# A change to a kernel

A Trainium2 kernel in raw Bass for eight cores. Each change is traced through the code before it is run; then its result is given, and at the end why.

## The inputs

From the reference program:

~~~python
D_MODEL = 1024
BATCH = 4
SEQ = 8192
DEPTH = 1
CHUNK = 64
MIX_WIDTH = D_MODEL
CONV_WIDTH = MIX_WIDTH // 2
CONV_GROUPS = 8
CONV_K = 3
GMLP_WIDTH = MIX_WIDTH - CONV_WIDTH
GMLP_HEADS = 8
GMLP_HEAD_DIM = GMLP_WIDTH // GMLP_HEADS
GMLP_BLOCK = 128
D_FF = 4 * D_MODEL
IN_PROJ = 3 * CONV_WIDTH + 2 * GMLP_WIDTH
EPS = 1e-6
kernel_name = "hybrid_conv_gmlp_parallel_block"
def setup_inputs(seed: int = 0) -> dict:
    key = jax.random.key(seed)
    ks = jax.random.split(key, 16)
    f32 = jnp.float32
    nrm = lambda k, shape, scale: (jax.random.normal(k, shape, f32) * scale)
    return {
        "x": jax.random.normal(ks[0], (BATCH, SEQ, D_MODEL), f32),
        "norm1_g": 1.0 + nrm(ks[1], (DEPTH, D_MODEL), 0.02),
        "w_in": nrm(ks[2], (DEPTH, D_MODEL, IN_PROJ), D_MODEL ** -0.5),
        "conv_w": nrm(ks[3], (DEPTH, CONV_WIDTH, CONV_K), CONV_K ** -0.5),
        "gmlp_ln_g": 1.0 + nrm(ks[4], (DEPTH, GMLP_WIDTH), 0.02),
        "gmlp_ln_b": nrm(ks[5], (DEPTH, GMLP_WIDTH), 0.02),
        "gmlp_ws": nrm(ks[6], (DEPTH, GMLP_HEADS, GMLP_BLOCK, GMLP_BLOCK), GMLP_BLOCK ** -0.5),
        "gmlp_bs": 1.0 + nrm(ks[7], (DEPTH, GMLP_HEADS, GMLP_BLOCK), 0.02),
        "out_norm_conv_g": 1.0 + nrm(ks[8], (DEPTH, CONV_WIDTH), 0.02),
        "out_norm_gmlp_g": 1.0 + nrm(ks[9], (DEPTH, GMLP_WIDTH), 0.02),
        "w_out": nrm(ks[10], (DEPTH, MIX_WIDTH, D_MODEL), MIX_WIDTH ** -0.5),
        "norm2_g": 1.0 + nrm(ks[11], (DEPTH, D_MODEL), 0.02),
        "w_up": nrm(ks[12], (DEPTH, D_MODEL, D_FF), D_MODEL ** -0.5),
        "w_down": nrm(ks[13], (DEPTH, D_FF, D_MODEL), D_FF ** -0.5),
        "final_g": 1.0 + nrm(ks[14], (D_MODEL,), 0.02),
    }
~~~

## The kernel

This version passes the check below. Parts that the changes do not touch are left out, as marked.

~~~python
import contextlib
import random
import numpy as np
import concourse.bass as bass
import concourse.mybir as mybir
from concourse.bass_utils import run_bass_kernel_spmd
F32 = mybir.dt.float32
BF16 = mybir.dt.bfloat16
F16 = mybir.dt.float16
ALU = mybir.AluOpType
AF = mybir.ActivationFunctionType
NCORES = 8
D = 1024
SEQ = 8192
BATCH = 4
TOK = SEQ * BATCH // NCORES
MT = 512
NMT = TOK // MT
NGRP = NMT // 2
# ... lines 20 to 22 left out
KB = 1024
ENGS = ("pe", "act", "dve", "pool", "sp")
DMA_FIRST, DMA_LAT = 2.3, {"sp": 2.0, "act": 2.0, "pool": 3.5}
class Op:
    __slots__ = ("eng", "fn", "dma_key", "deps", "needs_inc", "sem", "semval", "waits", "idx", "occ", "dur",
# ... lines 28 to 32 left out
        self.ops, self.left, self.phys = [], 0, None
# ... lines 34 to 36 left out
    def keys(self):
        return [("ps", id(self))]
class Late:
    def __init__(self, bank, fn):
        self.bank, self.fn = bank, fn
    def rearrange(self, *a, **k):
        return Late(self.bank, lambda t: self.fn(t).rearrange(*a, **k))
    def ap(self):
        return self.fn(self.bank.phys)
def real(x):
    return x.ap() if isinstance(x, Late) else x
class Queues:
    def __init__(self, rate=310e3):
        self.rate, self.t, self.work = rate, DMA_FIRST, {"sp": [], "pool": []}
    def drain(self, work, until):
        t, end = self.t, {"sp": self.t, "pool": self.t}
        a, b = work["sp"], work["pool"]
        while (a or b) and t < until:
            heads = [q[0] for q in (a, b) if q]
            total = sum(h[1] for h in heads)
            step = min(min(h[0] / h[1] for h in heads) * total / self.rate, until - t)
# ... lines 58 to 65 left out
    def issue(self, eng, t, nbytes, weight):
# ... lines 67 to 69 left out
        self.work[eng].append([float(nbytes), weight])
        return self.drain({q: [list(x) for x in w] for q, w in self.work.items()}, 1e9)[eng] + DMA_LAT[eng]
class Sched:
    def __init__(self):
# ... lines 74 to 81 stand in the diff
        op.occ = occ
        op.dur = occ + 0.09 if dur is None else dur
        op.key, op.fixed = op.idx if key is None else key, key is not None
        op.banks = banks
        op.opens = None
        for b in banks:
            if not b.ops:
                op.opens = b
            b.ops.append(op)
            b.left += 1
# ... lines 92 to 116 stand in the diff
        draws = [{op: rnd.choice((0.0, 0.0, 1.0)) * rnd.uniform(1.0, 6.0) for op in dmas} for _ in range(6)]
        best = None
        for t in range(tries + 1):
# ... lines 120 to 141 left out
        for o, deps in best[2]:
# ... lines 143 to 147 left out
    def replay(self, order, late, lat=0.12):
        t_free = {e: 0.0 for e in ENGS}
        queues, cold, end = Queues(), 3.4, 0.0
        for o in order:
# ... lines 152 to 155 left out
            occ = o.occ
# ... lines 157 to 209 left out
    def place(self, ops, phys, lat=0.12):
# ... lines 211 to 282 left out
    def resolve(self):
        keys = []
        for op in self.ops:
            op.waits = [d for d in op.deps if not (d.eng == "pe" and op.eng == "pe")]
# ... lines 287 to 304 left out
    def emit(self, eng, e):
        waited = {}
        for op in self.by_eng[eng]:
            best = {}
            for d in op.waits:
                k = id(d.sem)
                if d.semval > best.get(k, (None, 0))[1]:
                    best[k] = (d.sem, d.semval)
            for k, (sem, val) in best.items():
                if waited.get(k, 0) >= val:
# ... lines 315 to 322 left out
class Arena:
    def __init__(self, nc, base):
        self.nc, self.base = nc, base
    def buf(self, name, off, shape, dt):
        esz = 4 if dt == F32 else 2
        n = int(np.prod(shape))
        t = self.nc.alloc_sbuf_tensor_at(name, [128] + list(shape), dt, offset=self.base + off)
        return Buf(t, off, n * esz // shape[0])
# ... lines 331 to 335 left out
    def keys(self, i=0, n=1):
        a = self.off + i * self.stride
        b = self.off + (i + n) * self.stride
        return [("sb", p) for p in range(a // KB, (b + KB - 1) // KB)]
def build_program():
    nc = bass.Bass("TRN2", target_bir_lowering=False)
# ... lines 342 to 348 stand in the diff
    wst_d = din("wst", [128, 8, 128])
    wv_d = din("wv", [128, 8, 512])
    wcxb_d = din("wcxb", [4, 128, 8 * 3 * 128])
    wu_d = din("wu", [128, 8, 512])
# ... lines 353 to 362 stand in the diff
        ar = Arena(nc, base)
        PS = [es.enter_context(nc.psum_tensor(f"PS{i}", [128, MT], F32)) for i in range(8)]
        PRM = ar.buf("PRM", 0, [NPRM], F32)
        ONESD = ar.buf("ONESD", 256, [128], BF16)
        ONESE = ar.buf("ONESE", 512, [128], BF16)
        ONE1 = ar.buf("ONE1", 768, [64], F16)
        SMALL = ar.buf("SMALL", 1 * KB, [64], F32)
        BIAS = ar.buf("BIAS", 2 * KB, [4, 128], F32)
# ... lines 371 to 405 stand in the diff
        CH = YB[:, 2, 0:4 * HW].rearrange("p (c j) -> p c j", c=4)
        ZH = YB[:, 3, 0:4 * HW].rearrange("p (c j) -> p c j", c=4)
        HQ = [ar.buf("HQ0", (o + 68) * KB, [8, HW], BF16), ar.buf("HQ1", (o + 69) * KB, [8, HW], F16)]
# ... lines 409 to 412 left out
        G1, G2, GF, GCONV, GGM, GLN, BLN, CW = 0, 8, 16, 24, 28, 32, 36, 40
        CONST, ONES = [("const",)], [("const0",)]
        def pcol(b, k):
            return PRM[:, b + k:b + k + 1]
        rot = {}
        def nxt(name, n):
            v = rot.get(name, 0)
            rot[name] = (v + 1) % n
            return v
        banks = []
        def bank8():
            return Bank(banks)
        def pe(bank, mms, reads):
            def fn(e):
                ins = None
                for (o_, l, r, st, sp) in mms:
                    ins = e.matmul(real(o_), lhsT=l, rhs=r, start=st, stop=sp, skip_group_check=True)
                return ins
            occ = sum(max(r.shape[-1], 64) for (_o, _l, r, _s, _p) in mms) / 2370.0
            S.add("pe", fn, reads=reads, writes=bank.keys(), occ=occ, dur=occ + 0.2, banks=[bank])
        def act(out, in_, func, reads, writes, n=MT, **kw):
            aps = sum(1 for v in kw.values() if not isinstance(v, (int, float)))
            S.add("act", lambda e: e.activation(out=out, in_=real(in_), func=func, **kw), reads=reads, writes=writes,
                  occ=(n / 1.2 + 100 + 70 * aps) / 1000, dur=(n / 1.2 + 290 + 70 * aps) / 1000,
                  banks=[in_.bank] if isinstance(in_, Late) else [])
        def dve(fn, reads, writes, n=MT, rate=1, src=None):
            S.add("dve", fn, reads=reads, writes=writes, occ=(n / rate + 90) / 960,
                  dur=(n / rate + 237) / 960, banks=[src.bank] if isinstance(src, Late) else [])
        def tt(out, in0, in1, op, reads, writes, n=MT, rate=1):
            dve(lambda e: e.tensor_tensor(out=out, in0=real(in0), in1=in1, op=op), reads, writes, n, rate, in0)
        def stt(out, in0, scalar, in1, op0, op1, reads, writes, n=MT):
            dve(lambda e: e.scalar_tensor_tensor(out=out, in0=real(in0), scalar=scalar, in1=in1, op0=op0, op1=op1),
                reads, writes, n + 53, 1, in0)
        def scale(ap, col, keys, n):
            dve(lambda e: e.tensor_scalar(out=ap, in0=ap, scalar1=col, scalar2=None, op0=ALU.mult), keys + CONST,
                keys, n, 4)
        def dma(eng, out, in_, reads, writes, dkey, nbytes, key=None, margin=0.5, packet=1.0):
            S.add(eng, lambda e: e.dma_start(out=out, in_=in_), reads=reads, writes=writes, dma_key=dkey,
                  nbytes=nbytes, occ=0.6 if eng == "sp" else 1.0, key=key, margin=margin, packet=packet)
        def rstd(out_ap, bank, n, writes, in_ap=None, reads=None):
            act(out_ap, bank[:, 0:n] if in_ap is None else in_ap, AF.Ln,
                (bank.keys() if reads is None else reads) + ONES, writes, n=n, bias=EPST, scale=1.0)
            act(out_ap, out_ap, AF.Exp, writes, writes, n=n, scale=-0.5)
        def halve(q, n):
            h = n // 2
            tt(q[:, 0:h, :], q[:, 0:h, :], q[:, h:n, :], ALU.add, q.keys(0, n), q.keys(0, h), n=h * MT, rate=2)
# ... lines 459 to 465 stand in the diff
            while n > rows:
                halve(q, n)
# ... lines 468 to 502 stand in the diff
            pe(bank, [(bank[:, 0:HW], ONESD[:, :], SQH[:, k, :], k == 0, k == 7) for k in range(8)],
               HQ[0].keys() + ONES)
            rstd(RSH, bank, HW, YB.keys(1))
            tt(HH, XH, RSH.unsqueeze(1).broadcast_to([128, 8, HW]), ALU.mult, YB.keys(0, 2), HQ[1].keys(), n=8 * HW)
# ... lines 507 to 513 left out
        def stage_v(m):
# ... lines 515 to 527 left out
            for t in range(4):
                act(VH[:, t, :], banks[t][:, :], AF.Identity, banks[t].keys() + [("lnr",)], VH.keys(t),
                    scale=LNR[:, t:t + 1])
# ... lines 531 to 537 stand in the diff
                              for k in range(k0, k0 + nk)], h.keys(k0, nk) + w.keys(k0, nk))
            act(Z[:, c, 128:640], bC[:, :], AF.Identity, bC.keys(), Z.keys(c))
            tt(Z[:, c, 128:640], bX[:, :], Z[:, c, 128:640], ALU.mult, bX.keys() + Z.keys(c), Z.keys(c))
            act(YA[:, c, :], Z[:, c, 128:640], AF.Identity, Z.keys(c) + CONST, YA.keys(c), scale=pcol(CW, 3 * c + 2))
            for i in (1, 0):
                stt(YA[:, c, :], Z[:, c, 126 + i:638 + i], pcol(CW, 3 * c + i), YA[:, c, :], ALU.mult, ALU.add,
# ... lines 544 to 550 stand in the diff
            pe(bS, [(bS[64 * hh:64 * hh + 64, t * 128:(t + 1) * 128],
                     VH[:, t, (2 * c + hh) * 64:(2 * c + hh + 1) * 64], WST[:, 2 * c + hh, :], True, True)
# ... lines 553 to 555 left out
            bias_b = BIAS[:, c, :].unsqueeze(1).broadcast_to([128, 4, 128])
            stt(YB[:, c, :].rearrange("p (t i) -> p t i", t=4), bS[:, :].rearrange("p (t i) -> p t i", t=4),
# ... lines 558 to 564 stand in the diff
                tt(YN[:, quad, :, :], src[:, :, ts], rs[:, ts].unsqueeze(1).broadcast_to([128, 4, MT // 2]), ALU.mult,
# ... lines 566 to 591 stand in the diff
               p.keys(0) + p.keys(3, 2), p.keys(3) + p.keys(5), n=8 * n, rate=2)
            tt(p[:, 6, :, :], p[:, 1, :, :], p[:, 5, :, :], ALU.add, p.keys(1) + p.keys(5), p.keys(6), n=4 * n, rate=2)
        def combine(p, dst, src, dkeys, reads, margin):
            i, lkey, skey = dkeys
            dma("pool", p[:, 0:4, :, :], src[i % 16].rearrange("p (a k n) -> p a k n", a=4, k=4), reads,
# ... lines 597 to 634 stand in the diff
            h2_sums()
        def h2_sums():
            tsum(lambda i, j, d: H2[:, i:j:d, :, :], h2k, 4 * MT)
        def h2k(q, k=None):
            a = H2.off + q * 4 * KB
# ... lines 640 to 656 stand in the diff
                          for k in range(4)], h2k(b) + w.keys(a))
            A, C, Dk = bA.keys(), bC.keys(), bD.keys()
            sn = SN[nxt("sn", 3)]
            def add(i, bank):
                tt(sn[:, i, :], bank[:, :], sn[:, i, :], ALU.add, bank.keys() + sn.keys(i), sn.keys(i))
# ... lines 662 to 677 left out
            prod(bA, P4, False, True)
            act(SN4[:, :], bA[:, :], AF.Relu, A, SN4.keys())
            act(A2[:, q, 4, :], SN4[:, :], AF.Square, SN4.keys(), a2k(q, 4))
# ... lines 681 to 689 stand in the diff
            add(0, d1, bD)
            prod(bC, P5, True, False)
            add(1, d2, bC)
            prod(bA, P6, False, False)
            add(1, d1, bA)
            prod(bC, P3, False, True)
            add(1, d1, bC)
            prod(bA, P7, False, False)
# ... lines 698 to 754 stand in the diff
            landed = [("landed",) + name]
            dma("pool", dst, src, gate[-3], keys + landed, ("w",) + name, nbytes, key=first(),
                packet=1.7)
            gate.append(landed)
        def consts(e):
# ... lines 760 to 762 left out
            return e.memset(EPST, EPS)
        S.add("dve", consts, writes=[("const0",)], occ=0.6)
# ... lines 765 to 772 stand in the diff
        wcxb = [wcxb_d[c].rearrange("p (k j n) -> p k j n", k=8, j=3) for c in range(4)]
        def load_c(c):
# ... lines 775 to 797 left out
        after = gate[-3]
        for i, (dst, src) in enumerate(((WSF[0], wst_d[:, 0:4, :]), (WSF[1], wst_d[:, 4:8, :]), (BSF, bsf_d))):
# ... lines 800 to 803 left out
        for i, kk, mm in ((0, 0, 0), (1, 1, 0), (2, 1, 1), (3, 0, 1)):
            wload(WO[:, i, :, :], wo_d[kk].rearrange("p (k n) -> p k n", k=4)[:, :, MT * mm:MT * (mm + 1)], WO.keys(i),
                  ("o", i), 1024 * KB)
            for k in range(4):
# ... lines 808 to 815 stand in the diff
        def bias():
            for h in range(2):
# ... lines 818 to 821 left out
            pe(bank, [(bank[64 * hh:64 * hh + 64, c * 128:(c + 1) * 128], ONE1[:, :], WST[:, 2 * c + hh, :], True, True)
                      for c in range(4) for hh in range(2)], WST.keys(0, 8) + CONST)
            tt(BIAS[:, :, :], bank[:, :].rearrange("p (c i) -> p c i", c=4),
               PRM[:, BLN:BLN + 4].unsqueeze(2).broadcast_to([128, 4, 128]), ALU.mult, bank.keys() + CONST, [("BIAS",)])
# ... lines 826 to 832 stand in the diff
        def refill(n):
            for _ in range(n):
                if pos["n"] < len(plan):
                    slots.append(load_w(pos["n"]))
                    pos["n"] += 1
        def up(q):
            (s,) = use(1)
            up_unit(q, s)
            refill(1)
# ... lines 842 to 848 stand in the diff
            last = m + 1 == NMT
# ... lines 850 to 856 stand in the diff
                        bias()
                stage_conv(m, c)
# ... lines 859 to 867 stand in the diff
            for c in range(4):
                stage_su(m, c)
# ... lines 870 to 884 left out
            out_proj(m)
            if not last:
# ... lines 887 to 914 stand in the diff
        dma_sems = {k: es.enter_context(nc.semaphore("dma_" + "_".join(str(x) for x in k))) for k in dma_keys}
        S.assign(eng_sems, dma_sems)
        block = es.enter_context(nc.Block())
        @block.tensor
        def _(e):
            S.emit("pe", e)
        @block.scalar
        def _(e):
            S.emit("act", e)
        @block.vector
        def _(e):
            S.emit("dve", e)
        @block.gpsimd
        def _(e):
            S.emit("pool", e)
        @block.sync
        def _(e):
            S.emit("sp", e)
            for k in dma_sems:
                if k[0] == "os":
                    e.wait_ge(dma_sems[k], S.final_dma[k])
    return nc
_CACHE = {}
def _host_inputs(inp):
# ... lines 939 to 952 left out
    bs = f(inp["gmlp_bs"][0])
    bsf = np.repeat(bs.reshape(4, 2, 1, 128), 64, axis=2).reshape(4, 128, 128).transpose(1, 0, 2)
    wst = f(inp["gmlp_ws"][0]).transpose(2, 0, 1)
# ... lines 956 to 969 stand in the diff
        "wu": f(w_in[:, :, 3].reshape(8, 128, 512).transpose(1, 0, 2)),
        "wcxb": f(w_in[:, :, [1, 2, 0]].transpose(3, 1, 0, 2, 4).reshape(4, 128, 3072)),
        "wo": f(w_out.transpose(0, 2, 1, 3).reshape(2, 128, 4096)),
# ... lines 973 to 976 left out
    for c in range(NCORES):
        b, half = c // 2, c % 2
        t0 = half * TOK
        xc = x[b, t0:t0 + TOK, :]
        xh = np.zeros((HW, D), np.float32)
# ... lines 982 to 988 stand in the diff
def kernel(**inputs):
    if "nc" not in _CACHE:
        _CACHE["nc"] = build_program()
    nc = _CACHE["nc"]
    maps = _host_inputs(inputs)
    res = run_bass_kernel_spmd(nc, maps, core_ids=list(range(NCORES)))
# ... lines 995 to 1000 stand in the diff
~~~

## The check

Each version is built for the chip and then run in the instruction-level simulator with its race detector on. The run must end, and the outputs must be finite and agree with the reference within bounds. A version can fail by a data race, a semaphore race, a deadlock, NaN or inf, wrong values, a read of memory that it has not written, or a refusal by the build. The simulator fills memory that was never written with NaN and refuses most reads of bytes that still belong to an earlier tile. The race detector takes semaphore waits and drains, with what follows from them, as order. Queue order serves between TensorE's matmuls and transposes, except in the row-tile case below; on another engine it does not order a compute instruction's write after an earlier compute instruction's read, whatever the distance. It also counts as data races, when nothing orders them, two engines on one PSUM bank and 32-partition quadrant, reads included; two matmuls from different row tiles of one tiling mode into one bank and quadrant; and two Pool instructions in which different Q7 cores both read or both write the same 16 partitions, the cores being counted from each operand's start partition. A wait on an engine's compute instruction covers its earlier compute instructions. Most reads of SBUF or PSUM bytes last written under another tensor's name are refused, padding included.

## Change 1, to the kernel above

~~~diff
--- before.py
+++ after.py
@@ -74,8 +74,9 @@
         self.ops = []
         self.last_w = {}
         self.readers = {}
+        self.groups = {}
     def add(self, eng, fn, reads=(), writes=(), occ=0.1, dur=None, dma_key=None, nbytes=0, key=None, banks=(), margin=0.0,
-            packet=1.0):
+            packet=1.0, group=None):
         op = Op()
         op.margin, op.packet = margin, packet
         op.eng, op.fn, op.dma_key, op.idx, op.nbytes = eng, fn, dma_key, len(self.ops), nbytes
@@ -92,25 +93,26 @@
         op.deps, op.needs_inc, op.sem, op.semval, op.waits = [], False, None, None, []
         deps = {}
         for k in reads:
-            w = self.last_w.get(k)
-            if w is not None:
+            for w in self.last_w.get(k, ()):
                 deps[id(w)] = w
         for k in writes:
-            w = self.last_w.get(k)
-            if w is not None:
+            joins = group is not None and self.groups.get(k, (None, None))[0] == group
+            for w in self.groups[k][1] if joins else list(self.last_w.get(k, ())) + self.readers.get(k, []):
                 deps[id(w)] = w
-            for r in self.readers.get(k, ()):
-                deps[id(r)] = r
         for k in reads:
             self.readers.setdefault(k, []).append(op)
         for k in writes:
-            self.last_w[k] = op
+            if group is not None and self.groups.get(k, (None, None))[0] == group:
+                self.last_w[k].append(op)
+                continue
+            self.groups[k] = (group, list(self.last_w.get(k, ())) + self.readers.get(k, []))
+            self.last_w[k] = [op]
             self.readers[k] = []
         deps.pop(id(op), None)
         op.deps = list(deps.values())
         self.ops.append(op)
         return op
-    def schedule(self, phys, rounds=8, tries=120):
+    def schedule(self, phys, rounds=8, tries=20):
         base = [(op, op.deps) for op in self.ops]
         rnd = random.Random(1)
         dmas = [op for op, _ in base if op.dma_key is not None]
@@ -342,7 +344,9 @@
     S = Sched()
     def din(name, shape):
         return nc.dram_tensor(name, shape, F32, kind="ExternalInput").ap()
-    xT = din("xT", [NMT, 128, 8 * MT])
+    xN = din("xN", [NMT, 4, 128, 1024])
+    xT0 = din("xT0", [128, 8 * MT])
+    gfr_d = din("gfr", [128, 1024])
     xh = din("xh", [128, 8, HW])
     prm_d = din("prm", [128, NPRM])
     bsf_d = din("bsf", [128, 4, 128])
@@ -353,10 +357,11 @@
     wo_d = din("wo", [2, 128, 4 * 1024])
     wup_d = din("wup", [16, 128, 2048])
     wdn_d = din("wdn", [16, 128, 2048])
-    oT = nc.dram_tensor("oT", [NMT, 128, 8 * MT], F32, kind="ExternalOutput").ap()
-    x1_d = nc.dram_tensor("x1_s", [NMT, 128, 8 * MT], F32, kind="Internal").ap()
-    rs_d = nc.dram_tensor("rs_s", [NMT, 128, MT], F32, kind="Internal").ap()
-    ws_d = nc.dram_tensor("ws_s", [32, 128, 3584], F16, kind="Internal").ap()
+    oN = nc.dram_tensor("oN", [NMT, 4, 128, 1024], F32, kind="ExternalOutput").ap()
+    x1_d = nc.dram_tensor("x1_s", [NMT, 4, 128, 1024], F32, kind="Internal").ap()
+    h2_d = nc.dram_tensor("h2_s", [NMT, MT, 1024], F16, kind="Internal").ap()
+    wsu_d = nc.dram_tensor("wsu_s", [16, 128, 3584], F16, kind="Internal").ap()
+    wsd_d = nc.dram_tensor("wsd_s", [2, 7, 128, 8, 512], F16, kind="Internal").ap()
     es = contextlib.ExitStack()
     with es:
         base = (nc.sbuf_base + 1023) // 1024 * 1024
@@ -371,35 +376,35 @@
         WST = ar.buf("WST", 4 * KB, [8, 128], F16)
         EPST = SMALL[:, 0:1]
         LNS, LNR, WMEAN = SMALL[:, 4:8], SMALL[:, 8:12], SMALL[:, 16:24]
+        SSX, SS1, SSF = SMALL[:, 36:40], SMALL[:, 40:44], SMALL[:, 48:56]
         o = 6
         WV = ar.buf("WV", o * KB, [8, 512], F16)
         WCXB = [ar.buf(f"WCXB{c}", (o + 8 + 6 * c) * KB, [8, 3, 128], F16) for c in range(4)]
         WU = ar.buf("WU", (o + 32) * KB, [8, 512], F16)
         DUMP = [ar.buf(f"DUMP{i}", (o + 40 + i) * KB, [MT], BF16) for i in range(2)]
+        DUMPW = ar.buf("DUMPW", (o + 40) * KB, [2, MT], BF16)
         Z = ar.buf("Z", (o + 42) * KB, [4, 640], F32)
         YA = ar.buf("YA", (o + 52) * KB, [4, MT], F32)
         YB = ar.buf("YB", (o + 60) * KB, [4, MT], F32)
         SQ = [ar.buf(f"SQ{i}", (o + a) * KB, [4, MT], BF16) for i, a in enumerate((78, 68))]
         YN = ar.buf("YN", (o + 68) * KB, [7, 4, MT // 2], F16)
-        X1Q = ar.buf("X1Q", (o + 70) * KB, [8, MT], BF16)
         HT = [ar.buf("HT0", (o + 126) * KB, [8, MT], F16), ar.buf("HT1", (o + 82) * KB, [8, MT], F16)]
-        XQ = [ar.buf("XQ0", (o + 126) * KB, [8, MT], BF16), ar.buf("XQ1", (o + 82) * KB, [8, MT], BF16)]
-        PREP = [ar.buf(f"PREP{i}", (o + 90 + 7 * i) * KB, [7, 4, 128], F16) for i in range(2)]
-        RS1 = [ar.buf(f"RS1{i}", (o + 104 + 2 * i) * KB, [MT], F32) for i in range(3)]
+        XQ = ar.buf("XQ", (o + 126) * KB, [8, MT], BF16)
+        PREP = [ar.buf(f"PREP{i}", (o + a) * KB, [7, 4, 128], F16) for i, a in enumerate((90, 97, 192))]
+        RS1 = [ar.buf(f"RS1{i}", (o + 104 + 2 * i) * KB, [MT], F32) for i in range(2)]
+        HTK = [ar.buf(f"HTK{i}", (o + a) * KB, [2, MT], F16) for i, a in enumerate((108, 198))]
         X = [ar.buf(f"X{i}", (o + a) * KB, [8, MT], F32) for i, a in enumerate((134, 110, 150))]
         WO = ar.buf("WO", (o + 166) * KB, [7, 4, MT], F16)
-        RS7 = ar.buf("RS7", (o + 194) * KB, [MT], F32)
         VH = ar.buf("VH", (o + 194) * KB, [4, MT], F16)
-        RING = [ar.buf(f"RING{i}", (o + 7 * i) * KB, [7, 4, 128], F16) for i in range(6)]
-        A2 = ar.buf("A2", (o + 42) * KB, [8, 7, MT], BF16)
-        SN = [ar.buf(f"SN{i}", (o + a) * KB, [3, MT], F32) for i, a in enumerate((98, 104, 182))]
+        RU = [ar.buf(f"RU{i}", (o + 8 * i) * KB, [7, 4, 128], F16) for i in range(6)]
+        RD = [ar.buf(f"RD{i}", (o + 8 * i) * KB, [8, 512], F16) for i in range(6)]
+        A2 = ar.buf("A2", (o + 48) * KB, [8, 7, MT], BF16)
+        SN = [ar.buf(f"SN{i}", (o + a) * KB, [3, MT], F32) for i, a in enumerate((104, 142, 182))]
         SN4 = ar.buf("SN4", (o + 110) * KB, [MT], F32)
-        XS = [ar.buf(f"XS{i}", (o + 142 + 4 * i) * KB, [2, MT], F32) for i in range(2)]
+        DUMPF = ar.buf("DUMPF", (o + 112) * KB, [2, MT], BF16)
         H2 = ar.buf("H2", (o + 114) * KB, [7, 4, MT], F16)
         R = [ar.buf("RA", (o + 150) * KB, [8, MT], F32), ar.buf("RB", (o + 166) * KB, [8, MT], F32)]
-        RS2 = [ar.buf(f"RS2{i}", (o + 190 + 2 * i) * KB, [MT], F32) for i in range(3)]
-        RSL = [ar.buf(f"RSL{i}", (o + 198 - 2 * i) * KB, [MT], F32) for i in range(2)]
-        FSQ = [ar.buf(f"FSQ{i}", (o + a) * KB, [2, MT], BF16) for i, a in enumerate((188, 112, 142, 144))]
+        GFR = ar.buf("GFR", (o + 188) * KB, [2, MT], F32)
         assert base + (o + 200) * KB <= nc.sbuf_top
         XH = YB[:, 0, 0:8 * HW].rearrange("p (k j) -> p k j", k=8)
         RSH = YB[:, 1, 0:HW]
@@ -459,7 +464,7 @@
         def warm(reads, n):
             bank = bank8()
             pe(bank, [(bank[:, 0:128], ONESD[:, :], ONESD[:, :], True, True)] * n, ONES + reads)
-        def stats(src, q, n, ones, rows=2, first=False, behind=[]):
+        def stats(src, q, n, ones, rows=2, first=False):
             bank = bank8()
             for j in range(0, n, 2):
                 act(q[:, j:j + 2, :], src[:, j:j + 2, :], AF.Square, src.keys(j, 2), q.keys(j, 2), n=2 * MT)
@@ -468,35 +473,64 @@
                 n //= 2
             for i in range(0, n, 2):
                 pe(bank, [(bank[:, :], ones[:, :], q[:, j, :], j == 0, j == n - 1) for j in (i, i + 1)],
-                   q.keys(i, 2) + ONES + behind)
+                   q.keys(i, 2) + ONES)
                 if first:
                     warm(q.keys(i, 2), 8 if i + 2 < n else 52)
             return bank
         def first(n=[-1000]):
             n[0] += 1
             return n[0]
-        def load_x(m, chain=None, js=range(4)):
+        def load_x(m, chain=None):
             b = X[(m + 1) % 3]
-            for j in js:
-                src = xT[m, :, 2 * MT * j:2 * MT * (j + 1)].rearrange("p (k t) -> p k t", k=2)
+            for j in range(4):
                 after = [] if chain is None else chain[-3]
                 landed = [("landed", "x", m, j)]
-                dma("sp" if m < 3 else "pool", b[:, 2 * j:2 * j + 2, :], src, after, b.keys(2 * j, 2) + landed,
+                dma("sp" if m < 3 else "pool", rows(b, j), xN[m, j], after, b.keys(2 * j, 2) + landed,
                     ("xl", m < 3, (m + 1) % 3, j),
                     4 * 128 * 2 * MT, key=first() if m < 3 else None, margin=0.5 if m < 2 else 4.0)
                 if chain is not None:
                     chain.append(landed)
-        def stage0_stats(m, behind=[]):
-            return stats(X[(m + 1) % 3], XQ[m % 2], 8, ONESD, 8 if m < 2 else 2, m == 0, behind)
+        def load_first(js):
+            for j in js:
+                src = xT0[:, 2 * MT * j:2 * MT * (j + 1)].rearrange("p (k t) -> p k t", k=2)
+                dma("sp", X[1][:, 2 * j:2 * j + 2, :], src, [], X[1].keys(2 * j, 2), ("xf", j), 4 * 128 * 2 * MT,
+                    key=first())
+        def rows(b, s):
+            return b[:, 2 * s:2 * s + 2, :].rearrange("p a n -> p (a n)")
+        def turn(out, in_, reads, writes, dkey, nbytes, group=None, margin=1.0):
+            S.add("sp", lambda e: e.dma_start_transpose(out=out, in_=in_), reads=reads, writes=writes, dma_key=dkey,
+                  nbytes=nbytes, occ=0.6, margin=margin, packet=1.0, group=group)
+        def squares(b, s, dump, acc, key):
+            act(dump[:, :, :], b[:, 2 * s:2 * s + 2, :], AF.Square, b.keys(2 * s, 2), dump.keys(0, 2) + [key],
+                n=2 * MT + 170, accum_out=acc)
+        def rstd_rows(ap, n, reads, writes):
+            act(ap, ap, AF.Ln, reads + ONES, writes, n=n, bias=EPST, scale=1.0 / D)
+            act(ap, ap, AF.Exp, writes, writes, n=n, scale=-0.5)
+        def normed_rows(b, s, col, reads):
+            i = nxt("htk", 2)
+            act(HTK[i][:, :, :], b[:, 2 * s:2 * s + 2, :], AF.Identity, b.keys(2 * s, 2) + reads, HTK[i].keys(0, 2),
+                n=2 * MT, scale=col)
+            return i, HTK[i][:, :, :].rearrange("p a n -> p (a n)"), HTK[i].keys(0, 2)
+        def x_stats(m):
+            b = X[(m + 1) % 3]
+            for s in range(4):
+                squares(b, s, DUMPW, SSX[:, s:s + 1], ("ssx", s))
+            keys = [("ssx", s) for s in range(4)]
+            rstd_rows(SSX, 4, keys, keys)
+        def x_norm(m):
+            b, h = X[(m + 1) % 3], HT[m % 2]
+            for s in range(4):
+                i, ap, keys = normed_rows(b, s, SSX[:, s:s + 1], [("ssx", s)])
+                turn(h[:, :, 128 * s:128 * s + 128], ap, keys, h.keys(0, 8), ("xt", i), 2 * 128 * 1024, group=("ht", m))
         def normalize(out, src, rs, k0, n):
-            tt(out[:, k0:k0 + n, :], src[:, k0:k0 + n, :] if src is not out else out[:, k0:k0 + n, :],
+            tt(out[:, k0:k0 + n, :], src[:, k0:k0 + n, :],
                rs[:, :].unsqueeze(1).broadcast_to([128, n, MT]), ALU.mult, src.keys(k0, n) + rs.keys(),
                out.keys(k0, n), n=n * MT)
-        def stage0_norm(m, bank, step=4):
-            rs = RS1[nxt("rs", 3)]
+        def first_norm(bank):
+            rs = RS1[nxt("rs", 2)]
             rstd(rs[:, :], bank, MT, rs.keys())
-            for k in range(0, 8, step):
-                normalize(HT[m % 2], X[(m + 1) % 3], rs, k, step)
+            for k in range(0, 8, 2):
+                normalize(HT[0], X[1], rs, k, 2)
         def halo():
             act(SQH, XH, AF.Square, YB.keys(0), HQ[0].keys(), n=256)
             bank = bank8()
@@ -531,7 +565,7 @@
         def stage_conv(m, c):
             h, w = HT[m % 2], WCXB[c]
             bC, bX, bB = bank8(), bank8(), bank8()
-            nk = 2 if m < 2 else 4
+            nk = 2 if m < 1 else 4
             for k0 in range(0, 8, nk):
                 for j, bank in enumerate((bC, bX, bB)):
                     pe(bank, [(bank[:, :], w[:, k, j, :], h[:, k, :], k == 0, k == 7)
@@ -544,7 +578,6 @@
                     Z.keys(c) + YA.keys(c) + CONST, YA.keys(c))
             tt(YA[:, c, :], bB[:, :], YA[:, c, :], ALU.mult, bB.keys() + YA.keys(c), YA.keys(c))
             act(Z[:, c, 126:128], Z[:, c, 638:640], AF.Identity, Z.keys(c), Z.keys(c), n=2)
-            return bC.keys() + bX.keys() + bB.keys()
         def stage_su(m, c):
             h = HT[m % 2]
             bS, bU = bank8(), bank8()
@@ -558,7 +591,7 @@
                 pcol(GLN, c), bias_b, ALU.mult, ALU.add, bS.keys() + [("BIAS",)] + CONST, YB.keys(c))
             tt(YB[:, c, :], bU[:, :], YB[:, c, :], ALU.mult, bU.keys() + YB.keys(c), YB.keys(c))
         def y_norm(src, q, quads):
-            rs = RS1[nxt("rs", 3)]
+            rs = RS1[nxt("rs", 2)]
             rstd(rs[:, :], stats(src, q, 4, ONESE), MT, rs.keys())
             for i, quad in enumerate(quads):
                 ts = slice(i * MT // 2, (i + 1) * MT // 2)
@@ -566,26 +599,27 @@
                    src.keys(0, 4) + rs.keys(), YN.keys(quad), n=2 * MT)
         def out_proj(m):
             x = X[(m + 1) % 3]
-            half = MT // 2
-            for dc in (0, 2):
+            for u in range(2):
                 def prod(bank, p, first, last):
                     a, b = p
-                    pe(bank, [(bank[:, half * u:half * (u + 1)], WO[:, a, k, (dc + u) * 128:(dc + u + 1) * 128],
-                               YN[:, b, k, :], first and u == 0 and k == 0, last and k == 3)
-                              for u in range(2) for k in range(4)],
+                    pe(bank, [(bank[:, :], YN[:, b, k, 128 * u:128 * u + 128], WO[:, a, k, :], first and k == 0,
+                               last and k == 3) for k in range(4)],
                        YN.keys(b) + WO.keys(a))
                 def add(h, d_, bank):
-                    v = x[:, d_:d_ + 2, half * h:half * (h + 1)]
-                    tt(v, bank[:, :].rearrange("p (u t) -> p u t", u=2), v, ALU.add,
-                       bank.keys() + x.keys(d_, 2), x.keys(d_, 2))
-                winograd(prod, add, dc)
-                for j in (dc // 2, dc // 2 + 2):
-                    dst = x1_d[m, :, 2 * MT * j:2 * MT * (j + 1)].rearrange("p (k t) -> p k t", k=2)
-                    dma("sp", dst, x[:, 2 * j:2 * j + 2, :], x.keys(2 * j, 2), [("x1", m, j)], ("xs", (m + 1) % 3, j),
+                    j = 2 * (2 * h + u) + d_
+                    tt(x[:, j, :], bank[:, :], x[:, j, :], ALU.add, bank.keys() + x.keys(j), x.keys(j))
+                winograd(prod, add, 0, 1)
+                for h in range(2):
+                    s = 2 * h + u
+                    squares(x, s, DUMPW, SS1[:, 2 * u + h:2 * u + h + 1], ("ss1", u, h))
+                    dma("sp", x1_d[m, s], rows(x, s), x.keys(2 * s, 2), [("x1", m, s)], ("xs", (m + 1) % 3, s),
                         4 * 128 * 2 * MT)
-            rs = RS1[nxt("rs", 3)] if m + 1 < NMT else RS7
-            rstd(rs[:, :], stats(x, X1Q, 8, ONESD), MT, rs.keys())
-            dma("sp", rs_d[m], rs[:, :], rs.keys(), [("rsd", m)], ("rss", m % 2), 4 * 128 * MT)
+                keys = [("ss1", u, h) for h in range(2)]
+                rstd_rows(SS1[:, 2 * u:2 * u + 2], 2, keys, keys)
+                for h in range(2):
+                    s = 2 * h + u
+                    i, ap, hk = normed_rows(x, s, SS1[:, 2 * u + h:2 * u + h + 1], [("ss1", u, h)])
+                    dma("sp", h2_d[m, 128 * s:128 * s + 128, :], ap, hk, [("h2d", m, s)], ("hs", i), 2 * 128 * 1024)
         def wsum(p, n):
             tt(p[:, 4, :, :], p[:, 3, :, :], p[:, 2, :, :], ALU.add, p.keys(2, 2), p.keys(4), n=4 * n, rate=2)
             tt(p[:, 3:6:2, :, :], p[:, 0:1, :, :].broadcast_to([128, 2, 4, n]), p[:, 3:5, :, :], ALU.subtract,
@@ -597,38 +631,40 @@
                 p.keys(0, 4), lkey, 4 * 128 * 2048, margin=margin, packet=1.7)
             wsum(p, 128)
             dma("sp", dst, p[:, :, :, :], p.keys(0, 7), [("ws", i)], skey, 2 * 128 * 3584, packet=1.4)
-        def ws(i):
-            return ws_d[i].rearrange("p (a k n) -> p a k n", a=7, k=4)
         def prep(i, n):
-            combine(PREP[n % 2], ws(i), wup_d if i < 16 else wdn_d, (i, ("pl", n % 2), ("ps", n % 2)), WO.keys(3) if n < 2 else [], 5.0)
+            b = PREP[n]
+            if i < 16:
+                dst, src = wsu_d[i].rearrange("p (a k n) -> p a k n", a=7, k=4), wup_d
+            else:
+                dst = wsd_d[(i - 16) // 8, :, :, i % 8, :].rearrange("a p (k n) -> p a k n", k=4)
+                src = wdn_d
+            combine(b, dst, src, (i, ("pl", n), ("ps", n)), WO.keys(3) if i < 2 else [], 5.0)
         P1, P2, P3, P4, P5, P6, P7 = (0, 3), (1, 4), (6, 1), (2, 6), (4, 2), (5, 5), (3, 0)
-        RG = len(RING)
-        def wslot():
-            return nxt("ring", RG)
+        RG = len(RU)
+        ORDER = (P1, P2, P5, P6, P3, P7, P4)
         def load_w(n):
-            s, i = wslot(), plan[n]
-            if n < 32 and i >= 24:
-                combine(RING[s], ws(i), wdn_d, (i, ("fl", s), ("fs", s)), [], 5.0)
+            s, kind = nxt("ring", RG), plan[n]
+            if kind[0] == "u":
+                b = RU[s]
+                dma("sp", b[:, :, :, :], wsu_d[kind[1]].rearrange("p (a k n) -> p a k n", a=7, k=4), [("ws", kind[1])],
+                    b.keys(0, 7), ("wl", s), 2 * 128 * 3584, margin=3.0, packet=1.4)
             else:
-                dma("sp", RING[s][:, :, :, :], ws(i), [("ws", i)], RING[s].keys(0, 7), ("wl", s), 2 * 128 * 3584,
-                    margin=3.0, packet=1.4)
+                b = RD[s]
+                dma("sp", b[:, :, :], wsd_d[kind[1], kind[2]], [("ws", 16 + 8 * kind[1] + q) for q in range(8)],
+                    b.keys(0, 8), ("wl", s), 2 * 128 * 4096, margin=3.0, packet=1.4)
             return s
         def tsum(v, kf, n, done=[]):
             tt(v(0, 3, 2), v(1, 3, 1), v(2, 4, 1), ALU.subtract, kf(1) + kf(2) + kf(3), kf(0) + kf(2), n=2 * n, rate=2)
             tt(v(5, 6, 1), v(2, 3, 1), v(1, 2, 1), ALU.subtract, kf(1) + kf(2), kf(5), n=n, rate=2)
             tt(v(6, 7, 1), v(4, 5, 1), v(5, 6, 1), ALU.add, kf(4) + kf(5), kf(6) + done, n=n, rate=2)
         def h2_part(g, h):
-            m, rs = 2 * g + h, RSL[h]
-            dma("pool", rs[:, :], rs_d[m], [("rsd", m)], rs.keys(), ("rsl", h), 4 * 128 * MT, margin=4.0)
-            for j in range(4):
-                xs = XS[nxt("xs", 2)]
-                src = x1_d[m, :, 2 * MT * j:2 * MT * (j + 1)].rearrange("p (k t) -> p k t", k=2)
-                dma("pool", xs[:, :, :], src, [("x1", m, j)], xs.keys(0, 2), ("xsl", rot["xs"]), 4 * 128 * 2 * MT,
-                    margin=4.0)
-                for k in (2 * j, 2 * j + 1):
-                    q = ((3, 2), (4, 1))[k // 4][h]
-                    stt(H2[:, q, k % 4, :], xs[:, k % 2, :], pcol(G2, k), rs[:, :], ALU.mult, ALU.mult,
-                        xs.keys(k % 2) + rs.keys() + CONST, h2k(q, k % 4))
+            m = 2 * g + h
+            for kk in range(2):
+                q = ((3, 2), (4, 1))[kk][h]
+                turn(H2[:, q, :, :], h2_d[m, :, 512 * kk:512 * kk + 512], [("h2d", m, s) for s in range(4)], h2k(q),
+                     ("h2t", q), 2 * 512 * 512, margin=4.0)
+                for k in range(4):
+                    scale(H2[:, q, k, :], pcol(G2, 4 * kk + k), h2k(q, k), MT)
         def h2_stage(g):
             h2_part(g, 0)
             h2_part(g, 1)
@@ -640,17 +676,16 @@
             return [("sb", p) for p in (range(a // KB, a // KB + 4) if k is None else [a // KB + k])]
         def a2k(q, j):
             return [("sb", (A2.off + (q * 7 + j) * KB) // KB)]
-        def load_r(g, o_, pace=[]):
+        def load_r(g, s, pace=[]):
             for h in range(2):
                 m = 2 * g + h
-                dma("pool", R[h][:, o_::4, :], x1_d[m].rearrange("p (k t) -> p k t", k=8)[:, o_::4, :],
-                    [("x1", m, o_ // 2), ("x1", m, 2 + o_ // 2)] + pace, R[h].keys(o_) + R[h].keys(o_ + 4), ("rl", h, o_),
+                dma("pool", rows(R[h], s), x1_d[m, s], [("x1", m, s)] + pace, R[h].keys(2 * s, 2), ("rl", h, s),
                     4 * 128 * 2 * MT, margin=4.0)
         def banks_acd():
             return bank8(), bank8(), bank8()
         def up_unit(q, s):
             bA, bC, bD = banks_acd()
-            w = RING[s]
+            w = RU[s]
             def prod(bank, p, first, last):
                 a, b = p
                 pe(bank, [(bank[:, :], w[:, a, k, :], H2[:, b, k, :], first and k == 0, last and k == 3)
@@ -681,9 +716,8 @@
             stt(A2[:, q, 1:3, :], sn[:, 0:2, :], 0.0, sn[:, 0:2, :], ALU.max, ALU.mult, sn.keys(0, 2),
                 a2k(q, 1) + a2k(q, 2), n=2 * MT)
             tsum(lambda i, j, d: A2[:, q, i:j:d, :], lambda j: a2k(q, j), MT, [("up", q)])
-        def winograd(prod, add, d1):
+        def winograd(prod, add, d1, d2):
             bA, bC, bD = banks_acd()
-            d2 = d1 + 4
             prod(bA, P1, True, False)
             add(0, d1, bA)
             prod(bD, P2, True, True)
@@ -698,57 +732,48 @@
             add(1, d2, bA)
             prod(bA, P4, False, True)
             add(0, d2, bA)
-        def down_unit(o_, s0, s1):
-            def prod(bank, p, first, last):
+        def down(finish):
+            chains = [{P1: bA, P6: bA, P7: bA, P4: bA, P2: bD, P5: bC, P3: bC}
+                      for bA, bC, bD in (banks_acd() for _ in range(4))]
+            adds = {P1: (0, 0), P2: (0, 0), P5: (1, 1), P6: (1, 0), P3: (1, 0), P7: (1, 1), P4: (0, 1)}
+            def step(p, w, s):
                 a, b = p
-                for hf, s in enumerate((s0, s1)):
-                    w = RING[s]
-                    pe(bank, [(bank[:, :], w[:, a, k, :], A2[:, 4 * hf + k, b, :], first and hf == 0 and k == 0,
-                               last and hf == 1 and k == 3) for k in range(4)],
-                       [x for k in range(4) for x in a2k(4 * hf + k, b)] + w.keys(a))
-            def addr(h, d_, bank):
-                tt(R[h][:, d_, :], bank[:, :], R[h][:, d_, :], ALU.add, bank.keys() + R[h].keys(d_),
-                   R[h].keys(d_))
-            winograd(prod, addr, o_)
-        def final(g):
-            rss = []
-            for h in range(2):
-                b, rs = R[h], RS2[nxt("rs", 3)]
-                rss.append(rs)
-                sq = FSQ if g < NGRP - 1 or h == 0 else FSQ[2:]
-                bank = bank8()
-                for j in range(4):
-                    f = sq[min(j, 1)]
-                    act(f[:, :, :], b[:, j::4, :], AF.Square, b.keys(j) + b.keys(j + 4), f.keys(0, 2), n=2 * MT)
-                    halve(f, 2)
-                    if j in (1, 2):
-                        tt(sq[0][:, 0, :], sq[0][:, 0, :], f[:, 0, :], ALU.add, sq[0].keys(0) + f.keys(0),
-                           sq[0].keys(0), rate=2)
-                    if j >= 2:
-                        f = sq[j - 2]
-                        pe(bank, [(bank[:, :], ONESD[:, :], f[:, 0, :], j == 2, j == 3)], f.keys(0) + CONST)
-                    if g == NGRP - 1:
-                        for k in (j, j + 4):
-                            act(b[:, k, :], b[:, k, :], AF.Identity, b.keys(k) + CONST, b.keys(k), scale=pcol(GF, k))
-                rstd(rs[:, :], bank, MT, rs.keys())
-            def piece(j, after):
-                for h in range(2):
-                    b, rs, m = R[h], rss[h], 2 * g + h
-                    bk = b.keys(j) + b.keys(j + 4)
-                    if g == NGRP - 1:
-                        tt(b[:, j::4, :], b[:, j::4, :], rs[:, :].unsqueeze(1).broadcast_to([128, 2, MT]), ALU.mult,
-                           bk + rs.keys(), bk, n=2 * MT)
-                    else:
-                        for k in (j, j + 4):
-                            stt(b[:, k, :], b[:, k, :], pcol(GF, k), rs[:, :], ALU.mult, ALU.mult,
-                                b.keys(k) + rs.keys() + CONST + after, b.keys(k))
-                    dma("sp", oT[m].rearrange("p (k t) -> p k t", k=8)[:, j::4, :],
-                        b[:, j::4, :], bk, [("out", m, j)], ("os", h, j), 4 * 128 * 2 * MT)
-            return piece
-        load_x(0, js=range(2))
+                bank = chains[s][p]
+                pe(bank, [(bank[:, :], A2[:, q, b, 128 * s:128 * s + 128], w[:, q, :], p in (P1, P2, P5) and q == 0,
+                           p in (P2, P3, P4) and q == 7) for q in range(8)],
+                   [x for q in range(8) for x in a2k(q, b)] + w.keys(0, 8))
+                h, d_ = adds[p]
+                b, j = R[h], 2 * s + d_
+                tt(b[:, j, :], bank[:, :], b[:, j, :], ALU.add, bank.keys() + b.keys(j), b.keys(j))
+            together = 7 if finish is None else 3
+            for p in ORDER[:together]:
+                w = RD[use(1)[0]]
+                for s in range(4):
+                    step(p, w, s)
+                refill(1)
+            if finish is not None:
+                ws = [RD[i] for i in use(4)]
+                for s in range(4):
+                    for p, w in zip(ORDER[3:], ws):
+                        step(p, w, s)
+                    finish(s)
+        def gains(g, s):
+            for h in (1, 0):
+                squares(R[h], s, DUMPF, SSF[:, 2 * s + h:2 * s + h + 1], ("ssf", s, h))
+                rstd_rows(SSF[:, 2 * s + h:2 * s + h + 1], 1, [("ssf", s, h)], [("ssf", s, h)])
+        def piece(g, s, after):
+            for h in (1, 0):
+                b = R[h]
+                for d_ in range(2):
+                    j = 2 * s + d_
+                    stt(b[:, j, :], b[:, j, :], SSF[:, 2 * s + h:2 * s + h + 1], GFR[:, d_, :], ALU.mult, ALU.mult,
+                        b.keys(j) + GFR.keys(d_) + [("ssf", s, h)] + after, b.keys(j))
+                dma("sp", oN[2 * g + h, s], rows(b, s), b.keys(2 * s, 2), [("out", 2 * g + h, s)], ("os", h, s),
+                    4 * 128 * 2 * MT)
+        load_first(range(2))
         dma("sp", XH, xh, [], YB.keys(0), ("misc", 4), 128 * KB, key=first())
         dma("sp", PRM[:, :], prm_d, [], [("prm",)], ("misc", 0), 4 * 128 * NPRM, key=first())
-        load_x(0, js=range(2, 4))
+        load_first(range(2, 4))
         x0 = X[1]
         gate = [x0.keys(2), x0.keys(4), x0.keys(6)]
         def wload(dst, src, keys, name, nbytes):
@@ -765,8 +790,7 @@
         dve(lambda e: e.tensor_copy(out=SMALL[:, 32:33], in_=EPST), [("const0",), ("prm",)], CONST, n=1)
         act(SMALL[:, 33:34], EPST, AF.Square, [("const0",)], [("table",)], n=1)
         halo()
-        b0 = stage0_stats(0)
-        stage0_norm(0, b0, 2)
+        first_norm(stats(X[1], XQ, 8, ONESD, 8, True))
         def gain(row, w, ks, col, n):
             for k in ks:
                 scale(row(k), pcol(col, k), w.keys(k), n)
@@ -808,8 +832,9 @@
                 scale(WO[:, i, k, :], pcol(GCONV, 4 * kk + k), WO.keys(i), MT)
         wsum(WO, MT)
         load_x(2, gate)
+        load_x(0, gate)
         halo_c(0)
-        first_banks = stage_conv(0, 0)
+        stage_conv(0, 0)
         halo_c(1)
         stage_conv(0, 1)
         stage_v(0)
@@ -826,7 +851,7 @@
             tt(BIAS[:, :, :], BIAS[:, :, :], BSF, ALU.add, [("BIAS",)] + WSB[2].keys(), [("BIAS",)])
         slots = []
         plan = [i for g in range(NGRP) for p in range(2) for i in
-                [8 * p + q for q in range(8)] + [16 + 8 * p + q for q in range(8)]]
+                [("u", 8 * p + q) for q in range(8)] + [("d", p, q[0]) for q in ORDER]]
         pos = {"n": 0}
         def use(n):
             return [slots.pop(0) for _ in range(n)]
@@ -842,7 +867,7 @@
         def prep_some(m):
             if m >= 1 and pos["prep"] < 24:
                 n = pos["prep"]
-                prep(n, n)
+                prep(n, n % 2)
                 pos["prep"] += 1
         pos["prep"] = 0
         for m in range(NMT):
@@ -850,7 +875,7 @@
             for c in range(1, 4):
                 if m == 0:
                     if c == 1:
-                        b0 = stage0_stats(1, first_banks)
+                        x_stats(1)
                         continue
                     halo_c(c)
                     if c == 2:
@@ -859,9 +884,9 @@
                 if c == 1:
                     prep_some(m)
                 if c == 1 and not last:
-                    b0 = stage0_stats(m + 1)
+                    x_stats(m + 1)
             if not last:
-                stage0_norm(m + 1, b0, 2 if m == 0 else 4)
+                x_norm(m + 1)
             y_norm(YA, SQ[0], (3, 2))
             if last:
                 refill(4)
@@ -887,28 +912,35 @@
                 stage_conv(m + 1, 0)
             if m + 3 < NMT:
                 load_x(m + 3)
-        piece = None
+        dma("pool", GFR[:, :, :].rearrange("p a n -> p (a n)"), gfr_d, [], GFR.keys(0, 2), ("gf",), 4 * 128 * 1024)
+        done = None
         for g in range(NGRP):
             for p in range(2):
                 for q in range(2 if g == 0 and p == 0 else 0, 8):
                     up(q)
+                    if g == 0 and p == 0:
+                        prep(22 + q, 2)
                     if p == 0 and q % 2:
-                        if piece is not None:
-                            piece(q // 2, [("up", (1, 3, 5, 7)[q // 2])])
+                        if done is not None:
+                            piece(g - 1, q // 2, [("up", (1, 3, 5, 7)[q // 2])])
                         if g > 0:
                             load_r(g, q // 2)
                         else:
-                            for o_ in ((0, 1), (2,), (3,))[q // 2 - 1]:
-                                load_r(g, o_, [("up", q - 2)])
+                            for s_ in ((0, 1), (2,), (3,))[q // 2 - 1]:
+                                load_r(g, s_, [("up", q - 2)])
+                if g == 0 and p == 0:
+                    prep(30, 2)
+                    prep(31, 2)
                 if p == 1 and g + 1 < NGRP:
                     h2_stage(g + 1)
-                for o_ in range(4):
-                    sa, sb_ = use(2)
-                    down_unit(o_, sa, sb_)
-                    refill(2)
-            piece = final(g)
-        for j in range(4):
-            piece(j, [])
+                def finish(s):
+                    gains(NGRP - 1, s)
+                    piece(NGRP - 1, s, [])
+                down(finish if g == NGRP - 1 and p == 1 else None)
+            done = g
+            if g < NGRP - 1:
+                for s in range(4):
+                    gains(g, s)
         S.schedule(PS)
         dma_keys = S.resolve()
         eng_sems = {e_: es.enter_context(nc.semaphore(f"sem_{e_}")) for e_ in ENGS}
@@ -956,14 +988,15 @@
     w_in = f(inp["w_in"][0]).reshape(8, 128, 5, 4, 128)
     w_out = f(inp["w_out"][0]).reshape(2, 4, 128, 1024)
     w_up = f(inp["w_up"][0]).reshape(2, 4, 128, 2, 2, 8, 128)
-    w_dn = f(inp["w_down"][0]).reshape(2, 2, 2, 4, 128, 2, 4, 128)
+    w_dn = f(inp["w_down"][0]).reshape(2, 2, 8, 128, 2, 512)
     quads = [(0, 0), (0, 1), (1, 1), (1, 0)]
     wup = np.stack([w_up[kk, :, :, :, i] for i, kk in quads])
     wup = wup.transpose(3, 4, 2, 0, 1, 5)
-    wdn = np.stack([w_dn[:, kk, :, :, :, i] for i, kk in quads])
-    wdn = wdn.transpose(1, 5, 2, 4, 0, 3, 6)
+    wdn = np.stack([w_dn[:, kk, :, :, i] for i, kk in quads])
+    wdn = wdn.transpose(1, 2, 3, 0, 4)
     shared = {
         "prm": np.ascontiguousarray(prm),
+        "gfr": np.ascontiguousarray(np.broadcast_to(f(inp["final_g"]).reshape(1, D), (128, D))),
         "bsf": np.ascontiguousarray(bsf),
         "wst": np.ascontiguousarray(wst),
         "wv": f(w_in[:, :, 4].reshape(8, 128, 512).transpose(1, 0, 2)),
@@ -982,7 +1015,8 @@
         if half == 1:
             xh[HW - 2:HW] = x[b, t0 - 2:t0, :]
         m = dict(shared)
-        m["xT"] = np.ascontiguousarray(xc.reshape(NMT, MT, 8, 128).transpose(0, 3, 2, 1)).reshape(NMT, 128, 8 * MT)
+        m["xN"] = np.ascontiguousarray(xc.reshape(NMT, 4, 128, D))
+        m["xT0"] = np.ascontiguousarray(xc[0:MT].reshape(MT, 8, 128).transpose(2, 1, 0)).reshape(128, 8 * MT)
         m["xh"] = np.ascontiguousarray(xh.T.reshape(8, 128, HW).transpose(1, 0, 2))
         maps.append(m)
     return maps
@@ -995,6 +1029,5 @@
     out = np.empty((BATCH, SEQ, D), np.float32)
     for c in range(NCORES):
         b, half = c // 2, c % 2
-        o = np.asarray(res.results[c]["oT"]).reshape(NMT, 128, 8, MT)
-        out[b, half * TOK:(half + 1) * TOK, :] = o.transpose(0, 3, 2, 1).reshape(TOK, D)
+        out[b, half * TOK:(half + 1) * TOK, :] = np.asarray(res.results[c]["oN"]).reshape(TOK, D)
     return out
~~~

### Trace

1. Hunks in order.
   - `Sched.add`: `last_w` becomes a list, and `groups` with `group=` are new. `tries` is 20.
   - DRAM: `xN`, `xT0`, `gfr`, `oN`, `h2_s`, `wsu_s`, `wsd_s`.
   - SBUF: `SSX/SS1/SSF`, `DUMPW`, one `XQ`, third `PREP`, two `RS1`, `HTK`, `RU/RD`, `A2` at 48, moved `SN`, `DUMPF`, `GFR`.
   - Input: `load_first`, row-major `load_x`, `turn`, `squares`, `x_stats`, `x_norm`, `first_norm`.
   - `stage_conv` returns nothing. `y_norm` rotates two `RS1`.
   - `out_proj` puts tokens on partitions and stores fp16 rows to `h2_d`.
   - `prep/load_w` split up and down weights. `h2_part` uses DMA transposes.
   - `down`, `gains` and `piece` replace `down_unit` and `final`. Host layouts and the main loop follow.

2. `groups`. The first turn of `x_norm(1)` stores as `groups[k][1]` the earlier writers and readers of the HT1 keys, then sets `last_w[k]=[op]`. Turns 2 to 4 join, take those same deps and append. A conv matmul reading `h.keys(k0,nk)` gets all four writers. Do the unordered four overlap? They write `h[:, :, 128*s:128*s+128]`: columns 0-127, 128-255, 256-383, 384-511, disjoint. A non-group write replaces the group tuple, so a later buffer on those KB keys takes the list of writers plus readers. Closed.

3. `HTK` and its semaphores. `nxt("htk",2)` gives i = 0,1,0,1. For s=2 the activation writes `HTK[0]` and so waits for the reader, turn s=0 with key ("xt",0); turn s=2 waits for that activation. Two ("xt",0) increments are never in flight together. ("hs",i) reads the same buffer and is waited on by the next activation in the same way. `resolve` drops only PE-to-PE deps, so the Ln, Exp and scaled Identity on ScalarE, linked by ("ssx",s), do wait on each other. The Trainium skill's DMA page warns of two DMAs in flight on one semaphore; here a buffer wait lies between each pair.

4. Are the transposes legal? They are fp16, issued from SP, with SBUF destinations and 128 or 512 rows. The DMA page allows 2-byte transposes on HWDGE and warns of two transposing streams; all of these are on SP. [128,1024] into [128,8,128], and [512,512] into `H2[:, q, :, :]` = [128,4,512], match in count. Whether the builder takes these shapes is not settled by the printed lines.

5. Tile 0. `load_first` fills `X[1]` feature-major; `stats` and `first_norm` read it. `load_x(0, gate)` later overwrites `X[1]` with token rows and its `b.keys(2*j,2)` waits for those readers. `out_proj(0)` then adds to rows. XQ and HT0 share 126-134; `first_norm` writes HT0 after the matmuls on XQ, by the keys. Tile 1 is in `X[2]`, which `x_stats(1)` reads; its load call is left out.

6. `out_proj`. The bank is [128 tokens, 512 outputs]: lhsT `YN[:, b, k, 128u:...]`, rhs `WO[:, a, k, :]`, one whole bank, starting at k=0 of a first product. For u=1, h=1, s=3 and j=6 or 7: tokens 384-511. `winograd(prod, add, 0, 1)` names the output halves, which agrees with x viewed as [2s+d_, 512]. `rstd_rows` scales by 1/D. Closed.

7. `down`. Original destinations: P1 (0,d1), P2 (0,d1), P5 (1,d2), P6 (1,d1), P3 (1,d1), P7 (1,d2), P4 (0,d2). The `adds` table is the same. bA runs P1,P6,P7,P4 and bC runs P5,P3, both orders kept by ORDER. Starts are at P1, P2, P5; stops at P2, P3, P4.
   - Are twelve logical banks too many for eight? At P1 four bA open; at P2 four bD make eight; each bD is released by its add, and P5 opens four bC: eight again. With `finish` the first three products run over all s, and the peak is also eight. In program order it fits. Whether `place` could hoist a later unit's bank between them is in lines left out.

8. Down weights. The host gives wdn as (P, q, r, quad, 512). `wsd_d[(i-16)//8, :, :, i%8, :]` receives [128,7,4,128]; `RD` reads [128,8,512] for one a. The a values of ORDER are 0,1,4,5,6,3,2, all seven.
   - Are preps recorded before the loads that read them? The m loop makes 0-23; the final loop makes 24-29 for q=2..7, then 30 and 31. Plan entry 8, the first "d" of p=0, is loaded once the ring slots of units 0 to 2 have turned over, after 16-23. The first p=1 "d" is entry 23, loaded in p=1, after 31. Closed.
   - In the last down, six slots are held at the start, the seventh comes with the first refill, and three uses leave four for `use(4)`.

9. Space and overlaps, relative to o. `A2` is 56 KiB, 48-104; SN 104-110, 142-148, 182-188; H2 114-142; R 150-182; GFR 188-192; PREP2 192-199; HTK1 198-200. The total ends at the asserted 200. All starts are whole KiB, so the keys cover sharing.
   - New overlap: `A2[:,1]` is 55-62 and YB starts at 60. Could an early `up(1)` be recorded before YB's last read? `refill(4)` fills slots 0-3 (0-31); slot 4 lies on WU, so up units come after `stage_su`. Whether they come after the second `y_norm` is in lines 870-884, left out; nothing printed shows a misorder.

10. H2 and output. `h2_part` waits for the four ("h2d",m,s) stores, transposes into quads 3,4 or 2,1 as before, then scales each k by G2. `gains` writes ("ssf",s,h) and `piece` reads it with `GFR.keys(d_)`, GFR's DMA being recorded before. `load_r(g,s)` follows `piece(g-1,s)` on the same rows, so it waits for the ("os",h,s) stores. SMALL columns 36-43 and 48-55 are clear of the printed uses. The host now reads `oN` directly as [TOK, D], matching rows 128*s.

11. Forecast. No fault is certain. The riskiest new access is the four unordered transposes into HT; disjoint columns and the list in `last_w` close it. The remaining doubts are hidden: bank placement during `down`, transpose shapes, and A2 over YB. A pass is the likeliest outcome.

Verdict before the run: it passes the check (chance of passing: 75 in 100).

### Result

The version read memory that it had not written, or went out of bounds.

~~~text
RuntimeError: Attempt to read data for sbuf tensor RU5_85 (id: 48) accessed memory that's potentially conflicting with
  - DUMPW_58 (line 331, 
~~~

## Trying a fix

The message, cut after DUMPW's line 331, says a read of RU5_85 (id 48) met bytes written as DUMPW_58. `RU[5]` spans o+40 to o+47, DUMPW o+40 to o+42. On the last tile `refill(4)` fills slots 0 to 3; the final loop starts at q=2, so units 0 and 1 come earlier, likely in the left-out lines before `out_proj(7)`, and refills there load slots 4 and 5. `out_proj(7)` then squares into DUMPW, over loaded weights; the keys keep that wrong order. The changed `squares(x, s, DUMPW, ...)` set it off. Needed: scratch dead throughout `out_proj`. YB's last block, o+66, is read before it, rewritten by the next `stage_su`, and lies above `A2[:, 1]`, ending at o+62. `x_stats` has no such slip: its last call precedes the refill.

~~~diff
--- before.py
+++ after.py
@@ -384,4 +384,5 @@
         DUMP = [ar.buf(f"DUMP{i}", (o + 40 + i) * KB, [MT], BF16) for i in range(2)]
         DUMPW = ar.buf("DUMPW", (o + 40) * KB, [2, MT], BF16)
+        DUMPO = ar.buf("DUMPO", (o + 66) * KB, [2, MT], BF16)
         Z = ar.buf("Z", (o + 42) * KB, [4, 640], F32)
         YA = ar.buf("YA", (o + 52) * KB, [4, MT], F32)
@@ -612,5 +613,5 @@
                 for h in range(2):
                     s = 2 * h + u
-                    squares(x, s, DUMPW, SS1[:, 2 * u + h:2 * u + h + 1], ("ss1", u, h))
+                    squares(x, s, DUMPO, SS1[:, 2 * u + h:2 * u + h + 1], ("ss1", u, h))
                     dma("sp", x1_d[m, s], rows(x, s), x.keys(2 * s, 2), [("x1", m, s)], ("xs", (m + 1) % 3, s),
                         4 * 128 * 2 * MT)
~~~

`DUMPO` covers o+66 to o+68, clear of every ring slot, of YN at o+68 and of the two early A2 units; its keys order it after YB's readers and before the next `stage_su` or `up(2)`. No space is added. The failing read is at unit 5, so YB's reads and the transposes had already run. What follows, the token-major `down`, the gains and the output values, has not yet run and may hide another fault. Chance of passing: 80 in 100.

The patched version passed the check.

The pass confirms that scratch at o+66 closes the refused read and that nothing behind it fails the check; the patched version was not run on a chip. The patch cures the fault and keeps the change whole. On earlier tiles its writes now share YB's last KiB keys, so the next `stage_su` for c=3 waits for them. By the printed offsets o+64 would also do (not run). The "likely" placement rested on left-out lines, but the printed code after `out_proj(m)` records no units. Whether slot 5 is filled by unit 1's refill or by a further refill in those lines cannot be read here; the message shows that its load came before the dump. Not all the transposes had run at the refused read: those of `h2_stage(g + 1)` come after unit 5.

## Why change 1 failed

The check refuses most reads of bytes last written under another tensor's name. The keys order load, dump and read, so this is no race: the bytes are simply the wrong ones. Before the change `out_proj` squared into `X1Q` at `(o + 70)`, clear of the ring. By the code a chip would be harmed too, multiplying squares as weights (not run).

The trace in hindsight. Step 9 went wrong. It states "All starts are whole KiB, so the keys cover sharing." Keys give order; they do not keep a loaded value alive across a later write to the same KiB. The step spoke of slots 0 to 4, but did not set `DUMPW` at `(o + 40)` beside `RU` at `(o + 8 * i)`.

Step 6 passed `out_proj` as closed after checking shapes and scaling, without asking where its new `squares` puts its output. Step 11's "The remaining doubts are hidden" was wrong as well: the overlap of `DUMPW` and `RU[5]` stood in the printed offsets.

The printed code was enough to raise the question: `range(2 if g == 0 and p == 0 else 0, 8)` and no unit recorded after the last `out_proj` put units 0 and 1 before it, and `refill(4)` with the `refill(1)` inside `up` makes an earlier load of slot 5 likely. The lines that make the two calls are left out. Step 9's worry about `A2[:,1]` over `YB` was asked at the right moment of the program but of another pair; the patched version keeps those two offsets.

To carry over. When a change gives an existing stage a new scratch output, list every buffer on those bytes and ask, for the last trip as well, whether one holds a value that was written earlier, by a prefetch for instance, and is still to be read; dependency keys order such a write but do not protect the data.
